# A change to a kernel

A Trainium2 kernel in Tile. Each change is traced through the code before it is run; then its result is given, and at the end why.

## The inputs

From the reference program:

~~~python
D_MODEL = 2048
BATCH = 1
SEQ = 256
DEPTH = 1
D_MIX = D_MODEL
HEAD_DIM = 64
NSA_HEADS = 16
NSA_KV_GROUPS = 2
NSA_REP = NSA_HEADS // NSA_KV_GROUPS
NSA_WIDTH = NSA_HEADS * HEAD_DIM
KV_WIDTH = NSA_KV_GROUPS * HEAD_DIM
CMP_BLOCK = 32
CMP_STRIDE = 16
CMP_HIDDEN = 256
SEL_BLOCK = 64
SEL_TOPK = 16
WINDOW = 512
Q_BLOCK = 128
FORCED_SCORE = 1.0e4
SSM_WIDTH = D_MIX - NSA_WIDTH
SSM_HEADDIM = 64
SSM_HEADS = SSM_WIDTH // SSM_HEADDIM
SSM_GROUPS = 4
SSM_REP = SSM_HEADS // SSM_GROUPS
SSM_STATE = 128
CONV_WIDTH = 4
CHUNK = 256
XBC_WIDTH = SSM_WIDTH + 2 * SSM_GROUPS * SSM_STATE
ROPE_THETA = 500000.0
ROT_DIM = HEAD_DIM // 4
N_EXPERT_GROUPS = 4
EXPERTS_PER_GROUP = 8
N_EXPERTS = N_EXPERT_GROUPS * EXPERTS_PER_GROUP
EXPERT_TOPK = 2
D_EXPERT = 512
MOE_BLOCK = 128
DEEPNORM_ALPHA = (2 * DEPTH) ** 0.25
DEEPNORM_BETA = (8 * DEPTH) ** -0.25
NORM_EPS = 1e-5
PROJ_WIDTHS = (NSA_WIDTH, 6 * KV_WIDTH, 3 * NSA_HEADS, SSM_WIDTH, XBC_WIDTH, SSM_HEADS)
~~~

The reference program's inputs, by name, type and shape:

~~~text
x: float32 [1, 256, 2048]
positions: int32 [1, 256]
w_in: float32 [1, 2048, 4928]
cmp_k_pe: float32 [1, 32, 64]
cmp_k_w1: float32 [1, 2048, 256]
cmp_k_b1: float32 [1, 256]
cmp_k_w2: float32 [1, 256, 64]
cmp_v_pe: float32 [1, 32, 64]
cmp_v_w1: float32 [1, 2048, 256]
cmp_v_b1: float32 [1, 256]
cmp_v_w2: float32 [1, 256, 64]
conv_w: float32 [1, 4, 1, 2048]
conv_b: float32 [1, 2048]
dt_bias: float32 [1, 16]
a_log: float32 [1, 16]
d_skip: float32 [1, 16]
ssm_norm_w: float32 [1, 1024]
w_out: float32 [1, 2048, 2048]
ln1_g: float32 [1, 2048]
ln1_b: float32 [1, 2048]
w_router_group: float32 [1, 2048, 4]
b_router_group: float32 [1, 4]
w_router_expert: float32 [1, 2048, 32]
b_router_expert: float32 [1, 32]
w_gate: float32 [1, 32, 2048, 512]
w_up: float32 [1, 32, 2048, 512]
w_down: float32 [1, 32, 512, 2048]
ln2_g: float32 [1, 2048]
ln2_b: float32 [1, 2048]
~~~

## The kernel

This version passes the check below. Parts that the changes do not touch are left out, as marked.

~~~python
import math
from contextlib import ExitStack
import numpy as np
import concourse.bass as bass
import concourse.tile as tile
from concourse import mybir
from concourse._compat import with_exitstack
F32 = mybir.dt.float32
F32R = mybir.dt.float32r
BF16 = mybir.dt.bfloat16
I32 = mybir.dt.int32
AF = mybir.ActivationFunctionType
OP = mybir.AluOpType
X = mybir.AxisListType.X
PSUM = bass.MemoryType.PSUM
P = 128
T = 256
D = 2048
KT = D // P
NEG = -1.0e30
ALPHA = 2.0 ** 0.25
EPS = 1e-5
TINY = float(np.finfo(np.float32).tiny)
INV_FREQ = (np.float32(500000.0) ** (-np.arange(0, 16, 2, dtype=np.float32) / np.float32(16))).astype(np.float32)
# ... lines 25 to 27 left out
MAGIC = 12582912.0
NE = 32
CAP = 64
FE = 512
NBLK = 7
RAW = (0, 1, 2, 3)
SPLIT = ((4, 5), (6, 7), (8, 9))
XT_HI, XT_LO = (10, 11), (12, 13)
QS = (14, 15)
KS = 16
YN_HI, YN_LO = 17, 18
XBC = (19, 20)
XTOK = (19, 20)
EARLY, CMP = 16, 19
CW1 = ((14, 15), (17, 18))
KHL, QHL = 20, (17, 20)
DXS, U2, ZS = 14, 15, 16
YS_HI, YS_LO = 10, 11
ACC = (12, 13)
HP = (17, 18)
RT = 19
XGS = 19
RING = (20, 14, 16, 15, 21, 22, 23, 0, 1, 2, 3, 8, 9, 4, 5, 6, 7, 10, 11) + ACC
WORK = 23
OVER = (4, 5, 6, 7)
def bcast_rows(ap, n=P):
    return bass.AP(tensor=ap.tensor, offset=ap.offset, ap=[[0, n]] + [list(d) for d in ap.ap])
@with_exitstack
def block_kernel(ctx: ExitStack, tc: tile.TileContext, I: dict, out: bass.AP):
    nc = tc.nc
    pe, dve, act, pool = nc.tensor, nc.vector, nc.scalar, nc.gpsimd
    consts = ctx.enter_context(tc.tile_pool(name="consts", bufs=1))
    big = ctx.enter_context(tc.tile_pool(name="big", bufs=1))
    ps = ctx.enter_context(tc.tile_pool(name="ps", bufs=1, space=PSUM))
    ctx.enter_context(tc.manual_schedule())
    BANKS = {"acc": 3, "s": 2, "t": 2, "o": 1}
    def bank(tag, name, dt=F32):
        return ps.tile([P, 512], dt, name=name, tag=tag, bufs=BANKS[tag])
    extra = {}
    def slot(i, name, dt=F32):
        if i > 20:
            return extra[0].tile([P, 2048], dt, name=name, tag=f"s{i}")
        return big.tile([P, 2048], dt, name=name, tag=f"s{i}")
    def f(ap):
        return ap.bitcast(F32)
    w_in, w_out = I["w_in"][0], I["w_out"][0]
    x_tok = [slot(XTOK[a], f"xtok{a}") for a in range(2)]
    def load_x(c):
        for a in range(2):
            nc.sync.dma_start(x_tok[a][:, c * 512:(c + 1) * 512], I["x"][0][a * P:(a + 1) * P, c * 512:(c + 1) * 512])
    early = slot(EARLY, "early")
    w_gd = early[:, :KT * 64].rearrange("p (k c) -> p k c", c=64)
    ident = consts.tile([P, P], F32, name="ident")
# ... lines 81 to 84 left out
    fr = fctx.enter_context(tc.tile_pool(name="front", bufs=1))
    wk = fctx.enter_context(tc.tile_pool(name="fwork", bufs=2))
# ... lines 87 to 90 left out
    pos_i = fr.tile([P, 2], I32, name="pos_i")
    nc.scalar.dma_start(pos_i, I["positions"][0].rearrange("(a p) -> p a", p=P))
    posc_i = fr.tile([16, 1], I32, name="posc_i")
# ... lines 94 to 96 left out
    dtb = fr.tile([P, 16], F32, name="dtb")
    nega = fr.tile([P, 16], F32, name="nega")
    dsk = fr.tile([P, 16], F32, name="dsk")
    cw2v = fr.tile([P, 2, 64], F32, name="cw2v")
    off, at = {}, 0
# ... lines 102 to 104 left out
    def load_gd(c):
        r = slice(512 * c, 512 * (c + 1))
        nc.sync.dma_start(w_gd[:, 4 * c:4 * c + 4, 0:48], w_in[r, 1792:1840].rearrange("(k p) c -> p k c", p=P))
        nc.sync.dma_start(w_gd[:, 4 * c:4 * c + 4, 48:64], w_in[r, 4912:4928].rearrange("(k p) c -> p k c", p=P))
    def load_small():
        for n, r in rows:
            a = I[n]
            nc.gpsimd.dma_start(prm[off[n]:off[n] + r, :], bass.AP(tensor=a.tensor, offset=a.offset, ap=[[P, r], [1, P]]))
        nc.gpsimd.dma_start(dtb, bcast_rows(I["dt_bias"][0]))
        nc.gpsimd.dma_start(nega, bcast_rows(I["a_log"][0]))
    def load_small2():
        for j, n in enumerate(("ln1_g", "ln1_b")):
            nc.sync.dma_start(prm2[16 * j:16 * j + 16, :], I[n][0].rearrange("(k p) -> k p", p=P))
            nc.sync.dma_start(ln1[:, j], I[n][0].rearrange("(p k) -> p k", p=P))
        nc.sync.dma_start(cw2v, I["cmp_v_w2"][0].rearrange("(k p) c -> p k c", p=P))
        nc.sync.dma_start(dsk, bcast_rows(I["d_skip"][0]))
    identb = fr.tile([P, P], BF16, name="identb")
    identr = fr.tile([P, P], F32R, name="identr")
    maskb = fr.tile([P, P], BF16, name="maskb")
    dve.memset(maskb, 0.0)
    pool.affine_select(maskb, maskb, pattern=[[-1, P]], compare_op=OP.is_ge, fill=NEG, base=0,
                       channel_multiplier=1)
    sel = early[:, 1568:1696].rearrange("p (j c) -> p j c", j=2)
# ... lines 128 to 131 left out
    tri = fr.tile([P, T], F32, name="tri")
    dve.memset(tri, 1.0)
    pool.affine_select(tri, tri, pattern=[[1, T]], compare_op=OP.is_ge, fill=0.0, base=0,
                       channel_multiplier=-1)
    cm01 = fr.tile([P, 2, 16], F32, name="cm01")
    dve.memset(cm01, 1.0)
    pool.affine_select(cm01, cm01, pattern=[[P, 2], [-16, 16]], compare_op=OP.is_ge, fill=0.0, base=-31,
                       channel_multiplier=1)
    blockm = fr.tile([P, 8], F32, name="blockm")
    dve.memset(blockm, 1.0)
    pool.affine_select(blockm, blockm, pattern=[[-16, 8]], compare_op=OP.is_ge, fill=0.0, base=0,
                       channel_multiplier=1)
    pool.affine_select(blockm, blockm, pattern=[[16, 8]], compare_op=OP.is_ge, fill=0.0, base=15,
                       channel_multiplier=-1)
    oh2 = early[:64, 1408:1440].rearrange("p (j c) -> p j c", j=2)
# ... lines 147 to 157 left out
    ones = consts.tile([P, P], F32, name="ones")
    dve.memset(ones, 1.0)
    onesb = consts.tile([P, P], BF16, name="onesb")
    dve.memset(onesb, 1.0)
    strictb = consts.tile([P, P], BF16, name="strictb")
    dve.memset(strictb, 1.0)
    pool.affine_select(strictb, strictb, pattern=[[1, P]], compare_op=OP.is_gt, fill=0.0, base=0,
                       channel_multiplier=-1)
    epsc = consts.tile([P, 1], F32, name="epsc")
    dve.memset(epsc, EPS)
    slots = consts.tile([P, P], F32, name="slots")
    pool.iota(slots, pattern=[[1, P]], base=1, channel_multiplier=0, allow_small_or_imprecise_dtypes=True)
    desc = consts.tile([P, NE], F32, name="desc")
    pool.iota(desc, pattern=[[-1, NE]], base=NE, channel_multiplier=0, allow_small_or_imprecise_dtypes=True)
    bi = consts.tile([P, 8], F32, name="bi")
    pool.iota(bi, pattern=[[1, 8]], base=0, channel_multiplier=0, allow_small_or_imprecise_dtypes=True)
    ln1 = consts.tile([P, 2, KT], F32, name="ln1")
    dve.tensor_copy(identb, ident)
    dve.tensor_copy(identr, ident)
    cmneg = fr.tile([P, 2, 16], F32, name="cmneg")
    dve.tensor_scalar(cmneg, cm01, -1.0, -NEG, op0=OP.add, op1=OP.mult)
    ohr = fr.tile([64, 16], F32R, name="ohr")
# ... lines 180 to 184 left out
    NP = len(pieces)
    raws, splits = {}, {}
    def load(i):
        if i >= NP:
            return
        n, c0, w, k4 = pieces[i]
        src = w_out if n[0] == "o" else w_in
        cols = 256 if n == "a" else 512
        t = slot(RAW[i % 4], f"raw{i}").rearrange("p (k c) -> p k c", k=4)[:, :, :cols]
        nc.sync.dma_start(t, src[k4 * 512:(k4 + 1) * 512, c0:c0 + cols].rearrange("(k p) c -> p k c", p=P))
        raws[i] = t
# ... lines 196 to 219 left out
    def x_t(c):
        for a in range(2):
            pt = bank("t", "p_xt")
            for k in range(4):
                pe.transpose(pt[:, k * P:(k + 1) * P], x_tok[a][:, (4 * c + k) * P:(4 * c + k + 1) * P], ident)
            ptv = pt.rearrange("p (k t) -> p k t", k=4)
            k0 = 4 * (c % 2)
            hi = xh[c // 2][:, k0:k0 + 4, a * P:(a + 1) * P]
            act.copy(hi, ptv)
            dve.tensor_tensor(xl[c // 2][:, k0:k0 + 4, a * P:(a + 1) * P], ptv, f(hi), op=OP.subtract)
    cw1 = []
    def load_cw1(j):
        kv, h = j // 2, j % 2
        src = I["cmp_k_w1" if kv == 0 else "cmp_v_w1"][0].rearrange("(k p) c -> p k c", p=P)
        if h == 0:
            cw1.append([slot(s, "cw1").rearrange("p (k c) -> p k c", c=256) for s in CW1[kv]])
        nc.sync.dma_start(cw1[kv][h], src[:, 8 * h:8 * h + 8])
    pcol = fr.tile([P, 156], F32, name="pcol")
    cs = fr.tile([P, 2, 2, 8], F32, name="cs")
    csc = fr.tile([16, 1, 2, 8], F32, name="csc")
    def params():
        p_prm = bank("t", "p_prm")
        pe.transpose(p_prm[:, :124], prm, ident[:124, :124])
        dve.tensor_copy(pcol[:, :124], p_prm[:, :124])
    def params2():
        p_prm = bank("t", "p_prm2")
        pe.transpose(p_prm[:, :32], prm2, ident[:32, :32])
        dve.tensor_copy(pcol[:, 124:156], p_prm[:, :32])
    def rope_table(tab, pos, n, cols, name):
        pf = fr.tile([n, cols, 1], F32, name=name + "_pf")
        dve.tensor_copy(pf[:, :, 0], pos)
        ang = fr.tile([n, cols, 2, 8], F32, name=name + "_ang")
        for j in range(8):
            dve.tensor_scalar(ang[:, :, :, j], pf.to_broadcast([n, cols, 2]), float(INV_FREQ[j]), None, op0=OP.mult)
        k = fr.tile([n, cols, 2, 8], F32, name=name + "_k")
# ... lines 255 to 265 left out
    def rope(dst, src, cos, sin, tmp):
        x1, x2 = src[..., 0:8], src[..., 8:16]
        dve.tensor_mul(tmp[..., 0:8], x2, sin)
        dve.tensor_mul(tmp[..., 8:16], x1, sin)
        dve.tensor_mul(dst[..., 0:8], x1, cos)
        dve.tensor_mul(dst[..., 8:16], x2, cos)
        dve.tensor_sub(dst[..., 0:8], dst[..., 0:8], tmp[..., 0:8])
        dve.tensor_add(dst[..., 8:16], dst[..., 8:16], tmp[..., 8:16])
    pacc = {}
    yh, yl = {}, {}
    def xk(tl, kt):
        return tl[kt // 8][:, kt % 8]
# ... lines 278 to 317 left out
    def half_done(i, n, last):
        split(i + 2, 1)
        if last:
            evac(n, 0, pacc[n][0])
        for fn, args in mid.get(i, []):
            fn(*args)
    cmp_ = {}
    gates = fr.tile([P, 2, 16, 3], F32, name="gates")
    dt = fr.tile([P, 2, 16], F32, name="dt")
    v_sb = fr.tile([P, 2, 2, P], F32, name="v_sb")
# ... lines 328 to 330 left out
    acc = {}
    stats = {}
    def conv(q4, b, p):
        cw0, cb0 = off["conv_w"], off["conv_b"]
        col = lambda r, ct: pcol[:, r + ct:r + ct + 1]
        cts = [4 * q4 + 2 * b + j for j in range(2)]
        src = [p[:, j * T:(j + 1) * T] for j in range(2)]
        dst = [xbc[q4 // 2][:, ct % 8] for ct in cts]
        for j in range(2):
            act.activation(dst[j], src[j], AF.Identity, scale=col(cw0 + 48, cts[j]), bias=col(cb0, cts[j]))
        for s in (1, 2, 3):
            for j in range(2):
                dve.scalar_tensor_tensor(dst[j][:, s:], src[j][:, :T - s], col(cw0 + 16 * (3 - s), cts[j]),
                                         dst[j][:, s:], op0=OP.mult, op1=OP.add)
    def evac_q(n, a, pq):
        p = pq.rearrange("p (h d) -> p h d", d=64)
        if a == 0:
            qhl[n] = slot(QHL[int(n[1])], "qhl", F32R).rearrange("p (a h u d) -> p a h u d", a=2, h=8, u=2)
        qr = wk.tile([P, 8, 64], F32, name="qr", tag="w2")
        act.activation(qr, p, AF.Copy, scale=0.125)
        tmp = wk.tile([P, 8, 16], F32, name="qrt")
        src = wk.tile([P, 8, 16], F32, name="qrs")
        dve.tensor_scalar(src, p[:, :, 0:16], 0.125, None, op0=OP.mult)
        rope(qr, src, cs[:, a, 0:1, :].to_broadcast([P, 8, 8]), cs[:, a, 1:2, :].to_broadcast([P, 8, 8]), tmp)
        qrs[n, a] = qr
    def split_q(n, a):
        qr, qh = qrs.pop((n, a)), qhl[n][:, a]
        act.copy(qh[:, :, 0], qr)
        dve.tensor_tensor(qh[:, :, 1], qr, f(qh[:, :, 0]), op=OP.subtract)
    def evac(n, a, pb):
# ... lines 361 to 368 left out
        elif n == "kv":
# ... lines 370 to 373 left out
            kr = wk.tile([P, 2, 2, 64], F32, name="kr", tag="w2")
            act.copy(kr, pk)
            dve.tensor_copy(v_sb[:, a], p[:, :, 1, :])
            tmp = wk.tile([P, 2, 2, 16], F32, name="krt", tag="qrt")
# ... lines 378 to 404 left out
    dta = fr.tile([P, 2, 16], F32, name="dta")
    nacs = fr.tile([P, 2, 16], F32, name="nacs")
    acr = fr.tile([64, T], F32R, name="acr")
    def gates_dt():
# ... lines 409 to 412 left out
        dneg = fr.tile([P, 2, 16], F32, name="dneg")
# ... lines 414 to 423 left out
    def decay_sums():
# ... lines 425 to 433 left out
        zero = wk.tile([64, T], F32, name="zero", tag="w1")
# ... lines 435 to 439 left out
    kcr = fr.tile([P, 2, 2, 16], F32R, name="kcr")
# ... lines 441 to 458 left out
    def cmp_hidden():
        ph = bank("t", "p_hid")[:, :256]
        for i in range(8):
            for kv in range(2):
                for j in range(2):
                    q = 32 * (2 * kv + j)
                    pe.matmul(ph[q:q + 32], kb[kv][:, 2 * i + j].rearrange("p g c -> p (g c)"),
                              cw1[kv][i // 4][:, (2 * i + j) % 8], start=(i == 0), stop=(i == 7),
                              skip_group_check=True)
        hs = wk.tile([P, 256], F32, name="hs", tag="w1")
        act.copy(hs, ph)
        cmp_[1] = hs
    def cmp_gelu():
# ... lines 472 to 476 left out
        for kv in range(2):
            b0 = off["cmp_k_b1" if kv == 0 else "cmp_v_b1"]
            ht = fr.tile([P, 2, 2, 16], F32, name=f"hidT{kv}")
# ... lines 480 to 484 left out
    def cmp_keys():
# ... lines 486 to 492 left out
        tmpc = fr.tile([16, 2, 16], F32, name="kct")
# ... lines 494 to 497 left out
    def cmp_keys_t():
        kc2 = cmp_[2]
        pkt = bank("t", "p_kct")[:, :32].rearrange("p (g c) -> p g c", g=2)
        for g in range(2):
            pe.transpose(pkt[:, g], kc2[:, g].rearrange("p u d -> p (u d)"), ident[:16, :16])
        dve.tensor_copy(kcr[:, :, 0], pkt)
        dve.tensor_tensor(kcr[:, :, 1], pkt, f(kcr[:, :, 0]), op=OP.subtract)
    vcb, pcT = {}, {}
    def cmp_values_rep(g):
        vcb["rep"] = wk.tile([P, 2, 8, 16], F32, name="rep", tag="w1")
        dve.tensor_copy(vcb["rep"], hidT[1][:, :, g, None, :].to_broadcast([P, 2, 8, 16]))
    def cmp_values(g):
        rep = vcb.pop("rep")
        vcb[g] = fr.tile([P, 8, 64], F32, name=f"vcb{g}")
        pvc = bank("t", "p_vc")[:, :64]
        for m in range(2):
            pe.matmul(pvc, rep[:, m].rearrange("p r c -> p (r c)"), cw2v[:, m], start=(m == 0), stop=(m == 1))
        dve.tensor_tensor(vcb[g], pvc[:, None, :].to_broadcast([P, 8, 64]),
                          blockm[:, :, None].to_broadcast([P, 8, 64]), op=OP.mult)
    ks_ = {}
    qs = {}
    def keys_t(a):
        if a == 0:
            ks_[0] = slot(KS, "kst", F32R).rearrange("p (h y g t) -> p h y g t", h=2, y=2, g=2)
        for h in range(2):
            pt = bank("t", "p_kt", F32R)
            for j in range(4):
                pe.transpose(pt[:, j * P:(j + 1) * P], khl[0][:, a, h, j].rearrange("p u d -> p (u d)"), identr)
            (act.copy if h else dve.tensor_copy)(
                ks_[0][:, h, :, :, a * P:(a + 1) * P], f(pt).rearrange("p (y g t) -> p y g t", y=2, g=2))
    def queries_t(half, a):
        if a == 0:
            qs[half] = slot(QS[half], f"qs{half}", F32R).rearrange("p (h t) -> p h t", t=T)
        for j in range(2):
            pt = bank("t", "p_qt", F32R)
            for h in range(4):
                pe.transpose(pt[:, h * P:(h + 1) * P], qhl[f"q{half}"][:, a, 4 * j + h].rearrange("p u d -> p (u d)"),
                             identr)
            (act.copy if j else dve.tensor_copy)(
                qs[half][:, 4 * j:4 * j + 4, a * P:(a + 1) * P], f(pt).rearrange("p (h t) -> p h t", h=4))
    def cmp_scores(g):
        for a in range(2):
            psc = bank("t", "p_sc")[:, :256].rearrange("p (h u c) -> p h u c", h=8, u=2)
            for h in range(8):
                pe.matmul(psc[:, h], qs[g][:, h, a * P:(a + 1) * P], kcr[:, g].rearrange("p u c -> p (u c)"),
                          start=True, stop=True)
            sc = wk.tile([P, 8, 16], F32, name="sc")
            dve.tensor_tensor(sc, psc[:, :, 0], cmneg[:, a, None, :].to_broadcast([P, 8, 16]), op=OP.add)
            dve.tensor_tensor(sc, sc, psc[:, :, 1], op=OP.add)
            scs[g, a] = sc
    def cmp_softmax(g, a):
        sc = scs[g, a]
        mx = wk.tile([P, 8], F32, name="scm")
# ... lines 551 to 554 left out
        sm = wk.tile([P, 8], F32, name="scs")
# ... lines 556 to 561 left out
    def cmp_probs_t(g):
        pt = bank("t", "p_pct")
        for a in range(2):
            pe.transpose(pt[:, a * P:(a + 1) * P], scs[g, a].rearrange("p h c -> p (h c)"), ident)
        pcT[g] = fr.tile([P, T], F32, name="pcT")
        act.copy(pcT[g], pt[:, :T])
    PR, PT = {}, {}
    def scores(h):
        g, hh = h // 8, h % 8
        pr = wk.tile([P, 2, 2, T], F32, name="pr")
        nm = wk.tile([P, 2, 2], F32, name="nm")
        sm = wk.tile([P, 2, 2], F32, name="sm")
# ... lines 574 to 591 left out
    def probs_t(h):
        pr = PR.pop(h)
        PT[h] = wk.tile([P, 2, 384], F32, name="pT")
        for y in range(2):
            pt = bank("t", "p_pt")[:, :384]
            pe.transpose(pt[:, 0:P], pr[:, 0, y, 0:P], ident)
            pe.transpose(pt[:, P:2 * P], pr[:, 1, y, 0:P], ident)
            pe.transpose(pt[:, 2 * P:3 * P], pr[:, 1, y, P:2 * P], ident)
            (act.copy if y else dve.tensor_copy)(PT[h][:, y], pt)
# ... lines 601 to 618 left out
    def xbc_silu(h):
        v = xbc[h].rearrange("p c t -> p (c t)")
        act.activation(v, v, AF.Silu)
    def xs_t(j, a):
        if j == 0 and a == 0:
            ssm["dxs"] = slot(DXS, "dxs").rearrange("p (a h d) -> p a h d", a=2, d=64)
        pt = bank("t", "p_xs")
        for i in range(4):
            pe.transpose(pt[:, i * P:(i + 1) * P], xbc[0][:, 4 * j + i, a * P:(a + 1) * P], ident)
        dve.tensor_tensor(ssm["dxs"][:, a, 8 * j:8 * j + 8], pt.rearrange("p (h d) -> p h d", d=64),
                          dt[:, a, 8 * j:8 * j + 8, None].to_broadcast([P, 8, 64]), op=OP.mult)
    def decays(i):
        g = i // 2
        if i % 2 == 0:
# ... lines 633 to 635 left out
            cbm = wk.tile([P, 384], F32, name="cbm", tag="pT")
# ... lines 637 to 643 left out
        dc = wk.tile([P, 2, 384], F32, name="dc", tag="pr")
# ... lines 645 to 656 left out
        py = bank("o", "p_y")[:, :T]
# ... lines 658 to 667 left out
    def z_silu(h):
        z = zs_[0][:, 4 * h:4 * h + 4].rearrange("p c t -> p (c t)")
        act.activation(z, z, AF.Silu)
    def gate_z(g):
        u = ssm["u2"][:, 2 * g:2 * g + 2]
        dve.tensor_mul(u, u, zs_[0][:, 2 * g:2 * g + 2])
    def norm_squares(g):
        u2 = ssm["u2"]
        if g == 0:
            yh["1"] = slot(YS_HI, "ys_hi", F32R).rearrange("p (c t) -> p c t", t=T)
            yl["1"] = slot(YS_LO, "ys_lo", F32R).rearrange("p (c t) -> p c t", t=T)
        ssm["sq", g] = wk.tile([P, 2, T], F32, name="sq", tag="w2")
        act.activation(ssm["sq", g], u2[:, 2 * g:2 * g + 2], AF.Square)
    def norm_var(g):
        sq = ssm.pop(("sq", g))
        pv = bank("t", "p_var")[:, :T]
        for n in range(2):
            pe.matmul(pv, ones, sq[:, n], start=(n == 0), stop=(n == 1))
        rs = wk.tile([P, T], F32, name="rs", tag="w1")
        act.activation(rs, pv, AF.Sqrt, scale=1.0 / 256.0, bias=epsc)
        ssm["rs", g] = rs
    def group_norm(g):
        u2 = ssm["u2"]
        rs = ssm.pop(("rs", g))
        dve.reciprocal(rs, rs)
        nw0 = off["ssm_norm_w"]
        for i in (2 * g, 2 * g + 1):
            dve.scalar_tensor_tensor(u2[:, i], u2[:, i], pcol[:, nw0 + i:nw0 + i + 1], rs, op0=OP.mult, op1=OP.mult)
    def norm_split(g):
        s = slice(2 * g, 2 * g + 2)
        act.copy(yh["1"][:, s], ssm["u2"][:, s])
        dve.tensor_tensor(yl["1"][:, s], ssm["u2"][:, s], f(yh["1"][:, s]), op=OP.subtract)
    def reload_x():
        for a in range(2):
            acc[a] = slot(ACC[a], f"acc{a}")
            nc.sync.dma_start(acc[a], I["x"][0][a * P:(a + 1) * P])
            stats[a] = consts.tile([P, 4, 6], F32, name=f"st{a}")
# ... lines 705 to 718 left out
    def router_weights():
        tmp = wk.tile([P, KT, 36], F32, name="rtt", tag="pr")
        dve.tensor_add(rt["sel"], ident[:, 0:36], ident[:, 64:100])
        pool.tensor_tensor(tmp, rt["w"], pcol[:, 140:156, None].to_broadcast([P, KT, 36]), op=OP.mult)
        dve.tensor_reduce(rt["bw"][:, 1], tmp.rearrange("p k c -> p c k"), axis=X, op=OP.add)
        pool.tensor_tensor(rt["w"], rt["w"], pcol[:, 124:140, None].to_broadcast([P, KT, 36]), op=OP.mult)
        dve.tensor_reduce(rt["bw"][:, 0], rt["w"].rearrange("p k c -> p c k"), axis=X, op=OP.add)
    def router_sums():
        pw = bank("t", "p_rw")[:, :72]
        pe.matmul(pw, ones, rt["bw"].rearrange("p v c -> p (v c)"), start=True, stop=True)
        dve.tensor_scalar(rt["cw"][:, 0], pw[:, :36], -1.0, None, op0=OP.mult)
        dve.tensor_tensor(rt["cw"][:, 1], pw[:, 36:], rt["b"], op=OP.add)
    def sums_t(c, a):
        pt = bank("t", "p_at")
        for k in range(4):
            pe.transpose(pt[:, k * P:(k + 1) * P], acc[a][:, c * 512 + k * P:c * 512 + (k + 1) * P], ident)
        act.copy(rt["at"][a], pt.rearrange("p (k t) -> p k t", k=4))
    def router(c, a):
        for k in range(4):
            pe.matmul(rt["lg"][:, a], rt["at"][a][:, k], rt["w"][:, 4 * c + k], start=False, stop=(k == 3),
                      skip_group_check=True)
    def router_t(c):
        if c == 0:
            rt["lt"] = bank("s", "p_lt")[:, :T]
        for k2, a, u in [(k2, a, u) for k2 in (0, 2) for a in range(2) for u in range(2)]:
            k = k2 + u
            pe.matmul(rt["lt"][64 * u:64 * u + 36, a * P:(a + 1) * P], rt["w"][:, 4 * c + k], rt["at"][a][:, k],
                      start=(c == 0 and k < 2 and a == 0), stop=(c == 2 and k > 1), skip_group_check=True)
    def router_back():
        lt = rt["lts"]
        dve.memset(lt, 0.0)
        for u in range(2):
            r = slice(64 * u, 64 * u + 36)
            (act.copy if u else dve.tensor_copy)(lt[r], rt["lt"][r])
    def router_sum():
        rt["lg"] = bank("s", "p_lg")[:, :72].rearrange("p (a c) -> p a c", a=2)
        for a in range(2):
            pe.matmul(rt["lg"][:, a], rt["lts"][:, a * P:(a + 1) * P], rt["sel"], start=(a == 0), stop=False,
                      skip_group_check=True)
    fill, mid = {}, {}
    def at_mid(i, fn, *args):
        mid.setdefault(i, []).append((fn, args))
    def at_piece(i, fn, *args):
        fill.setdefault(i, []).append((fn, args))
    at_mid(0, x_t, 2)
    at_mid(1, x_t, 3)
# ... lines 765 to 818 left out
    for g in range(4):
# ... lines 820 to 822 left out
        at_piece(43 + g, group_norm, g)
        at_mid(45 + g if g < 3 else 47, norm_split, g)
    at_piece(44, load_router)
    at_piece(46, router_weights)
    at_mid(48, router_sums)
    for c in range(3):
        for a in range(2):
            at_mid(50 + 2 * c, sums_t, c, a)
        at_piece(50 + 2 * c, router_t, c)
    at_piece(54, router_back)
    at_mid(55, router_sum)
    wgate, wup, wdown = I["w_gate"][0], I["w_up"][0], I["w_down"][0]
    LASTP = NE // 2 - 1
    DOWN = [(c, 512 * c, 512) for c in range(4)]
    DOWN_LAST = DOWN[:3] + [(3, 1536, 256), (3, 1792, 256)]
    items = []
    for pr in range(NE // 2):
        gu = [(nm, src, 2 * pr + u, q) for nm, src in (("g", wgate), ("u", wup)) for q in range(4) for u in range(2)]
        dn = [("d", wdown, 2 * pr + u, (lo, w)) for c, lo, w in (DOWN_LAST if pr == LASTP else DOWN) for u in range(2)]
        items += gu[:14] + dn[:5] + gu[14:] + dn[5:] if pr == 0 else gu + dn
    items += [("row", "ln2_g"), ("row", "ln2_b")]
    ring = {"next": 0, "tiles": {}, "free": list(RING)}
    def ring_load(n=1):
        for it in items[ring["next"]:ring["next"] + n]:
            at = ring["free"].pop(0)
            t = slot(at, "w" + it[0])
            if it[0] == "row":
                nc.sync.dma_start(t, bcast_rows(I[it[1]][0]))
                ring["tiles"][it] = t, at
                continue
            nm, src, e, q = it
            if nm == "d":
                lo, w = q
                t = t[:, :4 * w].rearrange("p (f d) -> p f d", f=4)
                nc.sync.dma_start(t, src[e].rearrange("(p f) d -> p f d", p=P)[:, :, lo:lo + w])
            else:
                nc.sync.dma_start(t, src[e].rearrange("(p q k) f -> p q (k f)", p=P, q=4)[:, q])
                t = t.rearrange("p (k f) -> p k f", f=FE)
            ring["tiles"][nm, e, q] = t, at
        ring["next"] += n
    def ring_take(*key):
        t, at = ring["tiles"].pop(key)
        if at not in ACC and at != WORK:
            ring["free"].append(at)
        return t
    def ring_fill():
        ring_load(len(ring["free"]))
    x_t(0)
    split(0)
# ... lines 872 to 874 left out
    for i in range(NP):
        split(i + 2, 0)
        mm(i)
        for fn, args in fill.get(i, []):
            fn(*args)
        if i == 44:
            ring_load(3)
        if i == 48:
            fctx.close()
            extra[0] = ctx.enter_context(tc.tile_pool(name="extra", bufs=1))
            mo = ctx.enter_context(tc.tile_pool(name="moe", bufs=1))
            mw = ctx.enter_context(tc.tile_pool(name="mwork", bufs=1))
            gb1 = mo.tile([8, 512], F32, name="gb1")
            for j, n in enumerate(("ln1_g", "ln1_b")):
                nc.sync.dma_start(gb1[4 * j:4 * j + 4], I[n][0].rearrange("(c d) -> c d", c=4))
            ring_load(4)
    ring_load(len(RING) - 9)
    hpm = {a: slot(HP[a], f"hp{a}").rearrange("p (k q) -> p k q", q=P) for a in range(2)}
    def norm_stats(a, st):
        mv = mo.tile([P, 2], F32, name=f"mv{a}")
        dve.bn_aggr(mv, st)
        rstd = mo.tile([P, 1], F32, name=f"rstd{a}")
        act.activation(rstd, mv[:, 1:2], AF.Sqrt, bias=epsc)
        dve.reciprocal(rstd, rstd)
        return mv, rstd
    lg = mo.tile([P, 2, 36], F32, name="lg")
# ... lines 901 to 903 left out
    alid = mo.tile([8, 8], F32, name="alid")
# ... lines 905 to 907 left out
    hv = [hpm[a].rearrange("p k q -> p q k") for a in range(2)]
    av = [acc[a].rearrange("p (q k) -> p q k", k=KT) for a in range(2)]
    for a in range(2):
        mv, rstd = ms[a]
        nmr = mo.tile([P, 1], F32, name=f"nmr{a}")
        dve.scalar_tensor_tensor(nmr, mv[:, 0:1], -1.0, rstd, op0=OP.mult, op1=OP.mult)
        ms[a] += (nmr,)
    for a in range(2):
        dve.scalar_tensor_tensor(lg[:, a], rt["cw"][:, 0], ms[a][0][:, 0:1], rt["lg"][:, a], op0=OP.mult, op1=OP.add)
    for a in range(2):
        dve.scalar_tensor_tensor(lg[:, a], lg[:, a], ms[a][1], rt["cw"][:, 1], op0=OP.mult, op1=OP.add)
    for c in range(4):
        for a in range(2):
            mv, rstd, nmr = ms[a]
            act.activation(hv[a][:, :, 4 * c:4 * c + 4], av[a][:, :, 4 * c:4 * c + 4], AF.Identity, scale=rstd, bias=nmr)
    RES = {}
    def res_rows(j, tag="acc"):
        RES[j] = bank(tag, "p_row")
        pe.matmul(RES[j], alid[:, j:j + 1].to_broadcast([8, P]), gb1, start=True, stop=True)
    res_rows(0)
    def residual(j):
        p = RES.pop(j)
        c = j % 4
        for a in range(2):
            s = slice(512 * c, 512 * c + 512)
            if j == 0:
                acc[a] = slot(ACC[a], f"sum{a}")
            if j < 4:
                dve.tensor_tensor(acc[a][:, s].rearrange("p (q k) -> p q k", k=KT),
                                  hpm[a].rearrange("p k q -> p q k")[:, 32 * c:32 * c + 32],
                                  p.rearrange("p (q k) -> p q k", k=KT), op=OP.mult)
            else:
                dve.tensor_tensor(acc[a][:, s], acc[a][:, s], p, op=OP.add)
    def small_t(name, shape, dt_=F32):
        return mo.tile([P] + list(shape), dt_, name=name)
    mg = small_t("mg", [2])
    dve.reduce_max(mg, lg[:, :, 0:4], axis=X)
    key4 = small_t("key4", [2, 4])
    for a in range(2):
        dve.scalar_tensor_tensor(key4[:, a], lg[:, a, 0:4], mg[:, a:a + 1], desc[:, :4], op0=OP.is_equal, op1=OP.mult)
    kg = small_t("kg", [2])
    dve.reduce_max(kg, key4, axis=X)
    dve.tensor_tensor(key4, key4, kg[:, :, None].to_broadcast([P, 2, 4]), op=OP.not_equal)
    el = small_t("el", [2, NE])
    for a in range(2):
        dve.scalar_tensor_tensor(el[:, a].rearrange("p (g e) -> p g e", g=4), key4[:, a, :, None].to_broadcast([P, 4, 8]),
                                 NEG, lg[:, a, 4:36].rearrange("p (g e) -> p g e", g=4), op0=OP.mult, op1=OP.add)
    dve.tensor_scalar(alid[:, 1:], ident[:8, 1:8], ALPHA, None, op0=OP.mult)
    res_rows(1)
    top = small_t("top", [2, 8])
    key = small_t("key", [2, NE])
    above = small_t("above", [2, NE])
    topk = small_t("topk", [2, 8])
    Mb = small_t("Mb", [2, NE], BF16)
    for a in range(2):
        dve.max(top[:, a], el[:, a])
    for a in range(2):
        dve.scalar_tensor_tensor(key[:, a], el[:, a], top[:, a, 1:2], desc, op0=OP.is_ge, op1=OP.mult)
        dve.tensor_scalar(above[:, a], el[:, a], top[:, a, 1:2], 64.0, op0=OP.is_gt, op1=OP.mult)
    dve.tensor_add(key, key, above)
    for a in range(2):
        dve.max(topk[:, a], key[:, a])
    for a in range(2):
        dve.tensor_scalar(Mb[:, a], key[:, a], topk[:, a, 1:2], None, op0=OP.is_ge)
    prk = bank("s", "p_rk")[:, :96].rearrange("p (a e) -> p a e", a=3)
    pe.matmul(prk[:, 0], strictb, Mb[:, 0], start=True, stop=True)
    pe.matmul(prk[:, 1], onesb, Mb[:, 0], start=True, stop=False)
    pe.matmul(prk[:, 1], strictb, Mb[:, 1], start=False, stop=True)
    pe.matmul(prk[:, 2], onesb, Mb[:, 0], start=True, stop=False)
    pe.matmul(prk[:, 2], onesb, Mb[:, 1], start=False, stop=True)
    R = small_t("R", [2, NE])
    dve.scalar_tensor_tensor(R, prk[:, 0:2], 1.0, Mb, op0=OP.add, op1=OP.mult)
    SEL, SW = {}, {}
    def one_hots(pr):
        S = mw.tile([P, 2, P], F32, name="S", bufs=2)
        dve.tensor_tensor(S.rearrange("p a (u s) -> p a u s", u=2), slots[:, None, None, :CAP].to_broadcast([P, 2, 2, CAP]),
                          R[:, :, 2 * pr:2 * pr + 2, None].to_broadcast([P, 2, 2, CAP]), op=OP.is_equal)
        SEL[pr] = S
    def gather(dst, S, c):
        pg = bank("t", "p_g")
        for k in range(4):
            for a in range(2):
                pe.matmul(pg[:, k * P:(k + 1) * P], hpm[a][:, 4 * c + k], S[:, a], start=(a == 0), stop=(a == 1))
        for k in range(4):
            kk = 4 * c + k
            if c % 2:
                act.activation(dst[:, kk], pg[:, k * P:(k + 1) * P], AF.Identity, scale=ln1[:, 0, kk:kk + 1],
                               bias=ln1[:, 1, kk:kk + 1])
            else:
                dve.tensor_scalar(dst[:, kk], pg[:, k * P:(k + 1) * P], ln1[:, 0, kk:kk + 1],
                                  ln1[:, 1, kk:kk + 1], op0=OP.mult, op1=OP.add)
    def weights_t(pr):
        S = SEL.pop(pr)
        for a in range(2):
            for u in range(2):
                s = slice(64 * u, 64 * u + 64)
                dve.tensor_scalar(S[:, a, s], S[:, a, s], wt[:, a, 2 * pr + u:2 * pr + u + 1], None, op0=OP.mult)
        pt = bank("o", "p_sw")[:, :T]
        for a in range(2):
            pe.transpose(pt[:, a * P:(a + 1) * P], S[:, a], ident)
        swT = mw.tile([P, T], F32, name="swT")
        act.copy(swT, pt)
        SW[pr] = swT
    def combine(swT, ys, lo, w, fin=None):
        s = slice(lo, lo + w)
        for a in range(2):
            pc = bank("acc", "p_co")[:, :w]
            pe.matmul(pc, swT[:, a * P:(a + 1) * P], ys, start=True, stop=True)
            dve.tensor_add(acc[a][:, s], acc[a][:, s], pc)
            if fin:
                for h in range(lo, lo + w, 256):
                    dve.bn_stats(fin[a][:, h // 256], acc[a][:, h:h + 256])
    def hidden(pg, pu):
        am, aT = WK[0][:, 0:512], WK[0][:, 512:1024].rearrange("p (q s) -> p q s", q=4)
        act.activation(am, pg, AF.Silu)
        dve.tensor_mul(am, am, pu)
        yield
        pt = bank("o", "p_ht")
        for q in range(4):
            pe.transpose(pt[:, q * P:(q + 1) * P], am[:, q::4], ident)
        act.copy(aT, pt.rearrange("p (q s) -> p q s", q=4))
        yield aT
    WK = {}
    wt = small_t("wt", [2, NE])
    cnt = small_t("cnt", [NE])
    def weights():
        eg = small_t("eg", [2, 4])
        dve.tensor_tensor(eg, lg[:, :, 0:4], mg[:, :, None].to_broadcast([P, 2, 4]), op=OP.subtract)
        act.activation(eg, eg, AF.Exp)
        r2 = small_t("r2", [2])
        dve.tensor_sub(r2, top[:, :, 1], top[:, :, 0])
        act.activation(r2, r2, AF.Exp)
        gg = small_t("gg", [2])
        dve.reduce_sum(gg, eg, axis=X)
        wa = small_t("wa", [2])
        dve.tensor_scalar(wa, r2, 1.0, None, op0=OP.add)
        dve.tensor_mul(wa, wa, gg)
        dve.reciprocal(wa, wa)
        wb = small_t("wb", [2])
        dve.tensor_mul(wb, wa, r2)
        dve.tensor_sub(wa, wa, wb)
        for a in range(2):
            dve.tensor_scalar(wt[:, a], el[:, a], top[:, a, 0:1], wa[:, a:a + 1], op0=OP.is_equal, op1=OP.mult)
            dve.scalar_tensor_tensor(wt[:, a], wt[:, a], wb[:, a:a + 1], Mb[:, a], op0=OP.add, op1=OP.mult)
    tabi = small_t("tabi", [9], I32)
    ind = small_t("ind", [8, NE])
    base = small_t("base", [8])
    def block_table():
        nb = small_t("nb", [NE])
        nb2 = small_t("nb2", [NE])
        dve.tensor_scalar(nb, cnt, float(CAP) + 0.5, None, op0=OP.is_gt)
        dve.tensor_scalar(nb2, cnt, float(CAP + P) + 0.5, None, op0=OP.is_gt)
        dve.tensor_add(nb, nb, nb2)
        dve.memset(nb2, 0.0)
        end = small_t("end", [NE])
        dve.tensor_tensor_scan(end, nb, nb2, 0.0, op0=OP.add, op1=OP.add)
        beg = small_t("beg", [NE])
        dve.tensor_sub(beg, end, nb)
        tmp = small_t("indt", [8, NE])
        bib = bi[:, :, None].to_broadcast([P, 8, NE])
        dve.tensor_tensor(ind, beg[:, None, :].to_broadcast([P, 8, NE]), bib, op=OP.is_le)
        dve.tensor_tensor(tmp, end[:, None, :].to_broadcast([P, 8, NE]), bib, op=OP.is_gt)
        dve.tensor_mul(ind, ind, tmp)
        tab = small_t("tab", [9])
        dve.tensor_tensor(tmp, ind, desc[:, None, :].to_broadcast([P, 8, NE]), op=OP.mult)
        dve.reduce_max(tab[:, 0:8], tmp, axis=X)
        dve.tensor_scalar(tab[:, 0:8], tab[:, 0:8], -1.0, float(NE), op0=OP.mult, op1=OP.add)
        dve.tensor_scalar(tab[:, 0:8], tab[:, 0:8], float(NE - 1), None, op0=OP.min)
        dve.tensor_copy(tab[:, 8:9], end[:, NE - 1:NE])
        dve.tensor_copy(tabi, tab)
        dve.tensor_tensor(tmp, ind, beg[:, None, :].to_broadcast([P, 8, NE]), op=OP.mult)
        dve.reduce_sum(base, tmp, axis=X)
        dve.tensor_sub(base, bi, base)
        dve.tensor_scalar(base, base, float(P), float(CAP), op0=OP.mult, op1=OP.add)
    st2 = {a: mo.tile([P, 8, 6], F32, name=f"st2{a}") for a in range(2)}
    one_hots(0)
    dve.tensor_copy(cnt, prk[:, 2])
    xg = slot(XGS, "xg").rearrange("p (k s) -> p k s", s=P)
    gather(xg, SEL[0], 0)
    gather(xg, SEL[0], 1)
    ring_fill()
    besides = {(0, "g", 0): [(gather, xg, SEL[0], 2)], (0, "g", 1): [(gather, xg, SEL[0], 3)],
               (0, "u", 0): [(weights,)],
               (1, "g", 0): [(res_rows, 4), (res_rows, 5)],
               (1, "g", 1): [(residual, 4), (residual, 5), (res_rows, 6), (res_rows, 7)],
               (1, "g", 2): [(residual, 6), (residual, 7)],
               (1, "u", 0): [(block_table,)]}
    for pr in range(NE // 2):
        pg, pu = bank("s", "p_gate"), bank("s", "p_up")
        for nm, pp in (("g", pg), ("u", pu)):
            for q in range(4):
                tl = [ring_take(nm, 2 * pr + u, q) for u in range(2)]
                for k in range(4):
                    kk = 4 * q + k
                    for u in range(2):
                        pe.matmul(pp[64 * u:64 * u + 64, :], xg[:, kk, 64 * u:64 * u + 64], tl[u][:, k],
                                  start=(kk == 0), stop=(kk == KT - 1), skip_group_check=True)
                ring_fill()
                for fn, *args in besides.get((pr, nm, q), []):
                    fn(*args)
        if pr < LASTP:
            one_hots(pr + 1)
        if pr == 0:
            WK[0] = slot(WORK, "work")
        hid = hidden(pg, pu)
        next(hid)
        if pr < LASTP:
            xg = slot(XGS, "xg").rearrange("p (k s) -> p k s", s=P)
            gather(xg, SEL[pr + 1], 0)
            gather(xg, SEL[pr + 1], 1)
        if pr == 0:
            residual(0)
            residual(1)
        aT = next(hid)
        weights_t(pr)
        late = None
        for i, (c, lo, w) in enumerate(DOWN_LAST if pr == LASTP else DOWN):
            tl = [ring_take("d", 2 * pr + u, (lo, w)) for u in range(2)]
            py = bank("acc", "p_dn")[:, :w]
            for q in range(4):
                for u in range(2):
                    pe.matmul(py[64 * u:64 * u + 64, :], aT[:, q, 64 * u:64 * u + 64], tl[u][:, q], start=(q == 0),
                              stop=(q == 3), skip_group_check=True)
            ring_fill()
            ys = WK[0][:, 1024 + 512 * (i % 2):1024 + 512 * (i % 2) + w]
            act.copy(ys, py)
            if pr < LASTP and c < 2:
                gather(xg, SEL[pr + 1], c + 2)
            if pr == 0 and c in (0, 1):
                res_rows(c + 2)
                residual(c + 2)
            if late:
                combine(*late)
            late = (SW[pr], ys, lo, w, st2 if pr == LASTP else None)
        combine(*late)
        SW.pop(pr)
    nblk = nc.values_load(tabi[0:1, 8:9], min_val=0, max_val=NBLK)
    ov = mw
    with tc.For_i(0, nblk, 1) as b:
        e = nc.values_load(tabi[0:1, bass.ds(b, 1)], engines=[mybir.EngineType.SP], min_val=0, max_val=NE - 1)
        indb = ov.tile([P, NE], F32, name="indb")
        dve.tensor_copy(indb, ind[:, bass.ds(b, 1), :].rearrange("p o e -> p (o e)"))
        baseb = ov.tile([P, 1], F32, name="baseb")
        dve.tensor_copy(baseb, base[:, bass.ds(b, 1)])
        S = ov.tile([P, 2, P], F32, name="oS", tag="S", bufs=2)
        rs = ov.tile([P, 2, 2], F32, name="ors")
        for a in range(2):
            t1 = ov.tile([P, NE], F32, name="ot1")
# ... lines 1156 to 1160 left out
            dve.tensor_scalar(S[:, a], slots, rs[:, a, 0:1], None, op0=OP.is_equal)
        xg = slot(XGS, "oxg").rearrange("p (k s) -> p k s", s=P)
        for c in range(4):
            gather(xg, S, c)
        for a in range(2):
            dve.tensor_scalar(S[:, a], S[:, a], rs[:, a, 1:2], None, op0=OP.mult)
# ... lines 1167 to 1169 left out
        swT = ov.tile([P, T], F32, name="oswT", tag="swT")
# ... lines 1171 to 1173 left out
        for src, pp in ((wgate, pg), (wup, pu)):
            for q in range(4):
                t = slot(OVER[n % 4], "w_o")
                n += 1
                nc.sync.dma_start(t, src[bass.ds(e, 1)].rearrange("o (p q k) f -> p (o q) (k f)", p=P, q=4)[:, q])
                t = t.rearrange("p (k f) -> p k f", f=FE)
                for k in range(4):
                    kk = 4 * q + k
                    pe.matmul(pp, xg[:, kk], t[:, k], start=(kk == 0), stop=(kk == KT - 1))
        hid = hidden(pg, pu)
        next(hid)
        aT = next(hid)
        for c in range(4):
            t = slot(OVER[n % 4], "w_o").rearrange("p (f d) -> p f d", f=4)
            n += 1
            nc.sync.dma_start(t, wdown[bass.ds(e, 1)].rearrange("o (p f) d -> p (o f) d", p=P)[:, :, c * 512:(c + 1) * 512])
            py = bank("acc", "p_dn")
            for q in range(4):
                pe.matmul(py, aT[:, q], t[:, q], start=(q == 0), stop=(q == 3))
            ys = WK[0][:, 1024 + 512 * (c % 2):1536 + 512 * (c % 2)]
            act.copy(ys, py)
            combine(swT, ys, 512 * c, 512, st2)
    gb = [ring["tiles"].pop(("row", n))[0] for n in ("ln2_g", "ln2_b")]
    mv = small_t("mv2", [2, 2])
    for a in range(2):
        dve.bn_aggr(mv[:, a], st2[a])
    rstd = small_t("rstd2", [2])
    act.activation(rstd, mv[:, :, 1], AF.Sqrt, bias=epsc)
    dve.reciprocal(rstd, rstd)
    nmr = small_t("nmr2", [2])
    dve.scalar_tensor_tensor(nmr, mv[:, :, 0], -1.0, rstd, op0=OP.mult, op1=OP.mult)
    units = [(a, slice(c * 512, (c + 1) * 512)) for a in range(2) for c in range(4)]
    for i, (a, s) in enumerate(units):
        if i % 2 == 0:
            continue
        act.activation(acc[a][:, s], acc[a][:, s], AF.Identity, scale=rstd[:, a:a + 1], bias=nmr[:, a:a + 1])
    for i in (0, 1, 3, 2, 5, 4, 7, 6):
        a, s = units[i]
        v = acc[a][:, s]
        if i % 2 == 0:
            dve.scalar_tensor_tensor(v, v, mv[:, a, 0:1], gb[0][:, s], op0=OP.subtract, op1=OP.mult)
            dve.scalar_tensor_tensor(v, v, rstd[:, a:a + 1], gb[1][:, s], op0=OP.mult, op1=OP.add)
        else:
            dve.tensor_mul(v, v, gb[0][:, s])
            pool.tensor_tensor(v, v, gb[1][:, s], op=OP.add)
        nc.sync.dma_start(out[0][a * P:(a + 1) * P, s], v)
_INS = ['x', 'positions', 'w_in', 'cmp_k_pe', 'cmp_k_w1', 'cmp_k_b1', 'cmp_k_w2', 'cmp_v_pe', 'cmp_v_w1',
        'cmp_v_b1', 'cmp_v_w2', 'conv_w', 'conv_b', 'dt_bias', 'a_log', 'd_skip', 'ssm_norm_w', 'w_out', 'ln1_g',
        'ln1_b', 'w_router_group', 'b_router_group', 'w_router_expert', 'b_router_expert', 'w_gate', 'w_up',
        'w_down', 'ln2_g', 'ln2_b']
def kernel(**inputs):
    import concourse.bacc as bacc
    from concourse.bass_utils import run_bass_kernel_spmd
    nc = bacc.Bacc("TRN2", target_bir_lowering=False, num_devices=1)
    arrays, aps = {}, {}
    for name in _INS:
        a = np.ascontiguousarray(inputs[name])
        arrays["in_" + name] = a
        aps[name] = nc.dram_tensor("in_" + name, a.shape, mybir.dt.from_np(a.dtype), kind="ExternalInput").ap()
    out = nc.dram_tensor("out", (1, T, D), F32, kind="ExternalOutput").ap()
# ... lines 1234 to 1238 left out
~~~

## The check

Each version is built for the chip and then run in the instruction-level simulator with its race detector on. The run must end, and the outputs must be finite and agree with the reference within bounds. A version can fail by a data race, a semaphore race, a deadlock, NaN or inf, wrong values, a read of memory that it has not written, or a refusal by the build. The simulator fills memory that was never written with NaN and refuses most reads of bytes that still belong to an earlier tile. Tile gives a tile its slot at its first write; tiles of one tag take their slots in the order in which the code first writes them, while other ready work may be reordered; a deadlock over slots is found when the kernel is built.

## Change 1, to the kernel above

~~~diff
--- before.py
+++ after.py
@@ -49,7 +49,6 @@
 XGS = 19
 RING = (20, 14, 16, 15, 21, 22, 23, 0, 1, 2, 3, 8, 9, 4, 5, 6, 7, 10, 11) + ACC
 WORK = 23
-OVER = (4, 5, 6, 7)
 def bcast_rows(ap, n=P):
     return bass.AP(tensor=ap.tensor, offset=ap.offset, ap=[[0, n]] + [list(d) for d in ap.ap])
 @with_exitstack
@@ -834,7 +833,7 @@
     wgate, wup, wdown = I["w_gate"][0], I["w_up"][0], I["w_down"][0]
     LASTP = NE // 2 - 1
     DOWN = [(c, 512 * c, 512) for c in range(4)]
-    DOWN_LAST = DOWN[:3] + [(3, 1536, 256), (3, 1792, 256)]
+    DOWN_LAST = [(c // 2, 256 * c, 256) for c in range(8)]
     items = []
     for pr in range(NE // 2):
         gu = [(nm, src, 2 * pr + u, q) for nm, src in (("g", wgate), ("u", wup)) for q in range(4) for u in range(2)]
@@ -887,6 +886,8 @@
             gb1 = mo.tile([8, 512], F32, name="gb1")
             for j, n in enumerate(("ln1_g", "ln1_b")):
                 nc.sync.dma_start(gb1[4 * j:4 * j + 4], I[n][0].rearrange("(c d) -> c d", c=4))
+            descf = mo.tile([P, NE], F32, name="descf")
+            dve.tensor_scalar(descf, desc, 1.0 / 64.0, None, op0=OP.mult)
             ring_load(4)
     ring_load(len(RING) - 9)
     hpm = {a: slot(HP[a], f"hp{a}").rearrange("p (k q) -> p k q", q=P) for a in range(2)}
@@ -956,15 +957,14 @@
     res_rows(1)
     top = small_t("top", [2, 8])
     key = small_t("key", [2, NE])
-    above = small_t("above", [2, NE])
     topk = small_t("topk", [2, 8])
     Mb = small_t("Mb", [2, NE], BF16)
     for a in range(2):
         dve.max(top[:, a], el[:, a])
     for a in range(2):
-        dve.scalar_tensor_tensor(key[:, a], el[:, a], top[:, a, 1:2], desc, op0=OP.is_ge, op1=OP.mult)
-        dve.tensor_scalar(above[:, a], el[:, a], top[:, a, 1:2], 64.0, op0=OP.is_gt, op1=OP.mult)
-    dve.tensor_add(key, key, above)
+        dve.scalar_tensor_tensor(key[:, a], el[:, a], top[:, a, 1:2], descf, op0=OP.is_ge, op1=OP.mult)
+    for a in range(2):
+        dve.scalar_tensor_tensor(key[:, a], el[:, a], top[:, a, 1:2], key[:, a], op0=OP.is_gt, op1=OP.add)
     for a in range(2):
         dve.max(topk[:, a], key[:, a])
     for a in range(2):
@@ -1084,14 +1084,13 @@
     dve.tensor_copy(cnt, prk[:, 2])
     xg = slot(XGS, "xg").rearrange("p (k s) -> p k s", s=P)
     gather(xg, SEL[0], 0)
-    gather(xg, SEL[0], 1)
     ring_fill()
-    besides = {(0, "g", 0): [(gather, xg, SEL[0], 2)], (0, "g", 1): [(gather, xg, SEL[0], 3)],
+    besides = {(0, "g", 0): [(gather, xg, SEL[0], 1), (gather, xg, SEL[0], 2)], (0, "g", 1): [(gather, xg, SEL[0], 3)],
                (0, "u", 0): [(weights,)],
                (1, "g", 0): [(res_rows, 4), (res_rows, 5)],
                (1, "g", 1): [(residual, 4), (residual, 5), (res_rows, 6), (res_rows, 7)],
                (1, "g", 2): [(residual, 6), (residual, 7)],
-               (1, "u", 0): [(block_table,)]}
+               (1, "u", 0): [(block_table,)], (LASTP, "u", 0): [(weights_t, LASTP)]}
     for pr in range(NE // 2):
         pg, pu = bank("s", "p_gate"), bank("s", "p_up")
         for nm, pp in (("g", pg), ("u", pu)):
@@ -1119,7 +1118,8 @@
             residual(0)
             residual(1)
         aT = next(hid)
-        weights_t(pr)
+        if pr < LASTP:
+            weights_t(pr)
         late = None
         for i, (c, lo, w) in enumerate(DOWN_LAST if pr == LASTP else DOWN):
             tl = [ring_take("d", 2 * pr + u, (lo, w)) for u in range(2)]
@@ -1141,6 +1141,7 @@
             late = (SW[pr], ys, lo, w, st2 if pr == LASTP else None)
         combine(*late)
         SW.pop(pr)
+    OVER = ring["free"][:4]
     nblk = nc.values_load(tabi[0:1, 8:9], min_val=0, max_val=NBLK)
     ov = mw
     with tc.For_i(0, nblk, 1) as b:
@@ -1207,16 +1208,25 @@
         if i % 2 == 0:
             continue
         act.activation(acc[a][:, s], acc[a][:, s], AF.Identity, scale=rstd[:, a:a + 1], bias=nmr[:, a:a + 1])
-    for i in (0, 1, 3, 2, 5, 4, 7, 6):
+    def scaled(i):
         a, s = units[i]
         v = acc[a][:, s]
         if i % 2 == 0:
             dve.scalar_tensor_tensor(v, v, mv[:, a, 0:1], gb[0][:, s], op0=OP.subtract, op1=OP.mult)
+        else:
+            dve.tensor_mul(v, v, gb[0][:, s])
+    def shifted(i):
+        a, s = units[i]
+        v = acc[a][:, s]
+        if i % 2 == 0:
             dve.scalar_tensor_tensor(v, v, rstd[:, a:a + 1], gb[1][:, s], op0=OP.mult, op1=OP.add)
         else:
-            dve.tensor_mul(v, v, gb[0][:, s])
             pool.tensor_tensor(v, v, gb[1][:, s], op=OP.add)
         nc.sync.dma_start(out[0][a * P:(a + 1) * P, s], v)
+    for fn, i in ((scaled, 0), (scaled, 1), (shifted, 1), (shifted, 0), (scaled, 3), (shifted, 3), (scaled, 2), (scaled, 5),
+                  (shifted, 2), (shifted, 5), (scaled, 4), (scaled, 7), (shifted, 4), (shifted, 7), (scaled, 6),
+                  (shifted, 6)):
+        fn(i)
 _INS = ['x', 'positions', 'w_in', 'cmp_k_pe', 'cmp_k_w1', 'cmp_k_b1', 'cmp_k_w2', 'cmp_v_pe', 'cmp_v_w1',
         'cmp_v_b1', 'cmp_v_w2', 'conv_w', 'conv_b', 'dt_bias', 'a_log', 'd_skip', 'ssm_norm_w', 'w_out', 'ln1_g',
         'ln1_b', 'w_router_group', 'b_router_group', 'w_router_expert', 'b_router_expert', 'w_gate', 'w_up',
~~~

### Trace

1. The hunks, in order.
 - a: the constant `OVER = (4, 5, 6, 7)` goes.
 - b: `DOWN_LAST` becomes eight pieces of 256 columns (tags of the ring slots, banks of tag "acc", `ys` halves, `st2` columns).
 - c: `descf` [128, 32] F32 in pool `mo`, written by DVE at i == 48.
 - d: `above` goes; `key` is built by two `scalar_tensor_tensor` calls.
 - e: `gather(xg, SEL[0], 1)` moves into `besides[(0,"g",0)]` (slot 19, bank tag "t").
 - f: `weights_t(LASTP)` moves to `besides[(LASTP,"u",0)]` (bank "o", tiles `S` and `swT`).
 - g: `OVER = ring["free"][:4]` after the expert loop.
 - h: the final normalisation is split into `scaled` and `shifted`.

2. `DOWN_LAST` keys. The list is (0,0,256), (0,256,256), (1,512,256), ..., (3,1792,256). `items` for pr = 15 stores `("d", wdown, 30 + u, (lo, w))`, and `ring_take("d", 2 * pr + u, (lo, w))` pops that key, in the same c-then-u order. Each load fills `t[:, :1024]` as f=4, d=256, and the matmuls read `tl[u][:, q]`, q 0..3, all inside those 1024 columns. No unwritten column is read.

3. Does a take find its tile loaded? Loads before the loop: 3 + 4 + (21 − 9 = 12) + 2 = 21. Items 19 and 20 (`gu[14:]` of pair 0) sit in slots 12 and 13, and item 6 in slot 23; these three are never returned, so 18 slots circulate. Total items: 15·24 + 32 + 2 = 394. Every pair of takes is followed by `ring_fill()`, so roughly 18 items stay ahead. The two rows load once the takes reach about item 376, inside the last pair's down pieces, where the tail now holds 16 down items rather than 10. When items are exhausted the slice is empty and nothing is popped from `free`. Keys are present throughout.

4. Down loop at pr = 15. i = 0: `ys` columns 1024..1279; i = 1: 1536..1791, then `combine` of i = 0; i = 2 writes 1024..1279 again, after the combine of i = 0 was traced, so the write-after-read is a tracked tile dependency. i = 7: columns 1536..1791, then combine of 6, and the last combine of 7 after the loop. In `combine`, `range(lo, lo+256, 256)` gives one h, `h // 256` = 0..7, so all eight columns of `st2[a]` [P, 8, 6] are written once, each over 256 elements; `bn_aggr` sees equal counts as before. The branches on `c` are guarded by `pr < LASTP` or `pr == 0`, so the repeated c values do nothing. The banks "acc" see one `p_dn` and two `p_co` per trip over three buffers, each evacuated before its third successor needs it. Each matmul output is 256 fp32 = 1 KiB, within one 2 KiB bank.

5. `descf`. `desc` lives in `consts`, filled by iota with 32..1, so it survives `fctx.close()`. Times 1/64 gives 0.5 down to 1/64, exact. Space: 128 B enter `mo` and the 256 B of `above` leave it; the sum does not grow. Might the DVE write touch bytes of the closed front pool while still in use? Readers of those tiles were traced earlier, and Tile orders the new owner behind their releases; such earlier readers do not wait on this later DVE instruction, so no cycle forms. `gb1` is placed the same way just above, though by DMA. Lines of `load_router` are left out, so where some `rt` tiles live is not visible, and the new hunk does not change the point of closing.

6. The key arithmetic. First: (el ≥ second) · desc/64. Then `scalar_tensor_tensor(key, el, top[1], key, is_gt, add)`: (el > second) + key. That is exactly the old 64·above + desc, divided by 64. A distinct top gives 1 + d/64 against d/64; a tie at the second place leaves the lowest index, having the greatest d, second in `topk`; a tie of first and second gives no is_gt and picks the two greatest d. Largest value 1.5 with step 1/64 is exact in fp32. Others stay 0, below `topk[1]` ≥ 1/64. Output and in1 are the same pattern, element by element, so the in-place form reads before it writes each element. Two SBUF inputs both start at partition 0, so the quadrant hang named in the Trainium skill on VectorE does not arise. The read of `key` after its write on the same engine is a dependency that the stage tracking RAW covers with a wait. No printed line still reads `above`.

7. The moved gather. `xg` chunk 1 holds kk 4..7, first read by q = 1 of "g" in pair 0. `besides[(0,"g",0)]` runs after the q = 0 matmuls (kk 0..3, chunk 0) and before q = 1, so the writes are traced first. Chunk 2 follows before q = 2, and chunk 3 after q = 1, before q = 3. `SEL[0]` exists when the dictionary is built, since `one_hots(0)` precedes it; `weights_t(0)` scales it only after "u". The two gathers take the two "t" banks, apart from the open groups in "s", so no `first_mm` clears bits of `pg`.

8. The moved `weights_t(15)`. `SEL[15]` is made by `one_hots(15)` at pr = 14. All four gathers from it are traced at pr = 14 (c 0, 1 after `next(hid)`, c 2, 3 in the down loop). Scaling S in place therefore comes after them, under a tracked write-after-read. No later line at pr = 15 reads `SEL[15]`; the guard `if pr < LASTP` avoids a second pop. `SW[15]` is set before `late = (SW[pr], ...)`. `swT` has one buffer: the pair-14 tile's last readers, in `combine(*late)` of pr = 14, are already traced. Bank "o": `p_sw` is evacuated by `act.copy(swT, pt)`, then `p_ht` follows; neither waits on something behind it. `wt` was written at pair 0. PE transposes between `pu` matmuls go to another bank.

9. `OVER`. Could it hold a row's slot, slot 23, or an accumulator? `ring_take` never returns 12, 13 or 23, and the rows' slots were popped from `free` when loaded and are not taken. At the end 18 − 2 = 16 entries are free, so `[:4]` has four distinct slots. Slots 17, 18 and 19 (hpm, xg) are not in `RING`. An entry such as 21 or 22 goes through `extra[0]` in `slot`, which is open. The previous tiles there were last read by traced matmuls, so each `w_o` can take its slot. Inside the loop 12 loads rotate over four slots, each with full 2048-column writes. `OVER` is bound before its two printed uses; lines 1171 to 1173 lie after it too.

10. The tail. Scaled order: 0, 1, 3, 2, 5, 4, 7, 6; shifted order: 1, 0, 3, 2, 5, 4, 7, 6. Eight of each, each shift after its own scale. Even units: (v − mean)·g, then ·rstd + b; odd units: ACT result ·g, then pool adds b, and the store comes last. GpSimd touches SBUF only. `mv`, `rstd`, `gb` are final bindings when the closures run. The columns of units are disjoint, so the interleaving changes no value.

11. Weighing. No place leads to a fault. The riskiest new access is the overflow loop's load into `ring["free"][:4]`, closed by the pop in `ring_load`, which keeps the row slots out; next is the in-place scaling of `SEL[15]`, closed by the gathers placed in pair 14. What is left is the unseen code around the pool closing. The forecast is that this version will pass.

Verdict before the run: it passes the check (chance of passing: 91 in 100).

### Result

The version passed the check.

## Why change 1 passed

A near version deadlocked:

~~~text
DeadlockException: Deadlock detected!
Tile w_o_8608 (needed by I-8504, BassTileLoopBlock from kernel.py::1147) is waiting for a slot of tag 's4' of pool 'big' (bufs=1); all of that tag's slots are held by wrow_8336.
If the tiles on a line above must be live at the same time, raise bufs= for their tag or give some of them another tag.
  line 1244, in kernel: with tile.TileContext(nc) as tc:
~~~

From that version to this one:

~~~diff
--- before.py
+++ after.py
@@ -50,5 +50,4 @@
 RING = (20, 14, 16, 15, 21, 22, 23, 0, 1, 2, 3, 8, 9, 4, 5, 6, 7, 10, 11) + ACC
 WORK = 23
-OVER = (4, 5, 6, 7)
 def bcast_rows(ap, n=P):
     return bass.AP(tensor=ap.tensor, offset=ap.offset, ap=[[0, n]] + [list(d) for d in ap.ap])
@@ -1143,4 +1142,5 @@
         combine(*late)
         SW.pop(pr)
+    OVER = ring["free"][:4]
     nblk = nc.values_load(tabi[0:1, 8:9], min_val=0, max_val=NBLK)
     ov = mw
~~~

The easiest place to break is the overflow loop, whose `w_o` tiles need four slots of `big` (bufs=1) while the two `ln2` rows stay live until `gb` is read after the loop. After the three slots that are never returned (23, 12, 13), 18 circulate in the order 20, 14, 16, 15, 21, 22, 0, 1, 2, 3, 8, 9, 4, 5, 6, 7, 10, 11. With eight pieces in `DOWN_LAST`, `items` has 394 entries. The rows are entries 392 and 393 counted from 0, which are loads 371 and 372, counted from 0, after the first 21; modulo 18 that gives positions 11 and 12, also counted from 0, slots 9 and 4.

The near version still had `OVER = (4, 5, 6, 7)`. Its message says `w_o_8608` waits for tag 's4', held by `wrow_8336`, which agrees with that count. The row's reader comes after the loop, so the slot cannot be released first. In the older passing kernel, with 388 entries, the rows fell in slots 22 and 0, and the fixed tuple was safe.

`OVER = ring["free"][:4]` takes only returned slots, here 5, 6, 7 and 10. The deciding rule, one slot per tag held until its last reader, comes from the code's `bufs=1` and the message.

The trace in hindsight. Step 9 decided it: it asked whether `OVER` could hold a row's slot and closed that with the `pop` in `ring_load` and the rows not yet taken. Its 16 free entries and step 3's 394 items recount correctly. It did not compute the rows' slots, 9 and 4, and did not need to. One detail of step 3 is false, without effect on the verdict: the rows do not load inside the last pair's down pieces but just before them, in the `ring_fill()` after items 374 and 375, the last "u" pair, are taken. The pass settles for this run the doubt of step 5 over the closed front pool, which rested on left-out lines; step 9's rotation also rested on the unprinted start of `n`. What a chip run would show is not run.

To carry over. When a change alters how many tiles go through a ring of single-buffer slots, recount which slots the still-live tiles land in, and check that any later code naming slots by hand avoids them or takes them from the free list.
